# A change to a kernel

A Trainium2 kernel in Tile for eight cores. Each change is traced through the code before it is run; then its result is given, and at the end why.

## The inputs

From the reference program:

~~~python
D_MODEL = 1024
BATCH = 1
SEQ = 1024
DEPTH = 1
D_MIX = D_MODEL
CONV_GROUPS = 4
CONV_WIDTH = D_MIX // 4
CONV_K = 3
SB_HEADS = 6
SB_HEAD_DIM = 64
SB_WIDTH = SB_HEADS * SB_HEAD_DIM
SB_BLOCK = 128
GLA_HEADS = 4
GLA_WIDTH = D_MIX - CONV_WIDTH - SB_WIDTH
GLA_DV = GLA_WIDTH // GLA_HEADS
GLA_DK = GLA_DV // 2
GLA_KEY_WIDTH = GLA_HEADS * GLA_DK
GLA_GATE_RANK = 16
GLA_GATE_NORM = 16.0
GLA_CHUNK = 64
PROJ_SIZES = (CONV_WIDTH, CONV_WIDTH, CONV_WIDTH,
              SB_WIDTH, SB_WIDTH, SB_WIDTH,
              GLA_KEY_WIDTH, GLA_KEY_WIDTH, GLA_WIDTH, GLA_WIDTH, GLA_GATE_RANK)
D_PROJ = 3 * CONV_WIDTH + 3 * SB_WIDTH + 2 * GLA_KEY_WIDTH + 2 * GLA_WIDTH + GLA_GATE_RANK
N_EXPERTS = 16
N_GROUPS = 4
EXPERTS_PER_GROUP = N_EXPERTS // N_GROUPS
TOP_K = 2
D_EXPERT = 512
ALPHA = (2 * DEPTH) ** 0.25
BETA = (8 * DEPTH) ** -0.25
LN_EPS = 1e-5
RMS_EPS = 1e-6
kernel_name = "hybrid_conv_sb_gla_grouped_moe_deepnorm"
_drawn_inputs = setup_float32
def setup_float32(seed: int = 0) -> dict:
    key = jax.random.key(0)
    ks = jax.random.split(key, 20)
    f32 = jnp.float32
    nrm = lambda k, shape, s: jax.random.normal(k, shape, f32) * s
    x = nrm(ks[0], (BATCH, SEQ, D_MODEL), 1.0)
    w_in = nrm(ks[1], (DEPTH, D_MODEL, D_PROJ), D_MODEL ** -0.5)
    conv_w = nrm(ks[2], (DEPTH, CONV_K, CONV_WIDTH), CONV_K ** -0.5)
    conv_b = nrm(ks[3], (DEPTH, CONV_WIDTH), 0.01)
    gla_w_gate2 = nrm(ks[4], (DEPTH, GLA_GATE_RANK, GLA_KEY_WIDTH), GLA_GATE_RANK ** -0.5)
    gla_b_gate = nrm(ks[5], (DEPTH, GLA_KEY_WIDTH), 0.01)
    gla_norm_w = 1.0 + nrm(ks[6], (DEPTH, GLA_DV), 0.01)
    w_out = nrm(ks[7], (DEPTH, D_MIX, D_MODEL), D_MIX ** -0.5 * BETA)
    ln1_g = 1.0 + nrm(ks[8], (DEPTH, D_MODEL), 0.01)
    ln1_b = nrm(ks[9], (DEPTH, D_MODEL), 0.01)
    router_w = nrm(ks[10], (D_MODEL, N_EXPERTS), D_MODEL ** -0.5)
    router_bias = nrm(ks[11], (N_EXPERTS,), 0.01)
    w1 = nrm(ks[12], (DEPTH, N_EXPERTS, D_MODEL, D_EXPERT), D_MODEL ** -0.5)
    w3 = nrm(ks[13], (DEPTH, N_EXPERTS, D_MODEL, D_EXPERT), D_MODEL ** -0.5)
    w2 = nrm(ks[14], (DEPTH, N_EXPERTS, D_EXPERT, D_MODEL), D_EXPERT ** -0.5 * BETA)
    ln2_g = 1.0 + nrm(ks[15], (DEPTH, D_MODEL), 0.01)
    ln2_b = nrm(ks[16], (DEPTH, D_MODEL), 0.01)
    return {"x": x, "w_in": w_in, "conv_w": conv_w, "conv_b": conv_b,
            "gla_w_gate2": gla_w_gate2, "gla_b_gate": gla_b_gate, "gla_norm_w": gla_norm_w,
            "w_out": w_out, "ln1_g": ln1_g, "ln1_b": ln1_b,
            "router_w": router_w, "router_bias": router_bias,
            "w1": w1, "w3": w3, "w2": w2, "ln2_g": ln2_g, "ln2_b": ln2_b}
def setup_float32(seed=0):
    import zlib
    import numpy as np
    out = dict(_drawn_inputs(seed))
    spreads = {}
    factors = {'conv_b': 6.544, 'gla_b_gate': 7.431, 'gla_norm_w': 5.377, 'ln2_g': 5.728, 'ln2_b': 5.715}
    for name, (base, spread) in spreads.items():
        noise = np.random.default_rng([zlib.crc32(name.encode()), seed]).standard_normal(out[name].shape)
        drawn = base * np.exp(spread * noise) if base else spread * noise
        out[name] = __import__('jax').numpy.asarray(drawn.astype(out[name].dtype))
    for name, factor in factors.items():
        out[name] = (out[name] * factor).astype(out[name].dtype)
    return out
def setup_inputs():
    return {k: jnp.asarray(v).astype(jnp.bfloat16) for k, v in setup_float32(0).items()}
~~~

## The kernel

This version passes the check below. Parts that the changes do not touch are left out, as marked.

~~~python
import math
import numpy as np
import ml_dtypes
import concourse.bass as bass
from concourse import mybir
from concourse.libnrt import PhysicalAddress, get_dma_mask_from_physical
from concourse.replica_groups import logical_to_physical_core_id
bf = mybir.dt.bfloat16
f32 = mybir.dt.float32
u32 = mybir.dt.uint32
ALU = mybir.AluOpType
ACT = mybir.ActivationFunctionType
AX = mybir.AxisListType
RG = [list(range(8))]
ALPHA = 2 ** 0.25
CAP = 160
TAIL = CAP - 128
LIM = CAP
SPL = 704
PIECES = [(0, slice(0, 256)), (0, slice(256, 512)), (1, slice(0, 320)), (1, slice(320, 512))]
def input_shard_spec():
    return {}
def _const_table():
# ... lines 24 to 27 left out
    def add(name, a):
        cols[name] = (sum(x.shape[1] for x in parts), a.shape[1])
        parts.append(a.astype(np.float32))
    add("lneg", -(p >= f).astype(np.float32))
    add("oneneg", -np.ones((128, 128)))
    add("rst8", np.broadcast_to(np.tile((np.arange(8) > 0), 2)[None], (128, 16)))
    add("ones", np.ones((128, 128)))
    add("mgla", ((p <= f) & (p // 64 == f // 64)))
    add("slots", np.broadcast_to(np.arange(CAP)[None], (128, CAP)))
    idx = np.zeros((128, 8, 3))
    idx[:, :, 0] = np.arange(128)[:, None]
    idx[:, :, 1] = 128 * np.arange(8)[None]
    idx[:, :, 2] = 1
    add("idx", idx.reshape(128, 24))
    comb = np.zeros((128, 3))
    comb[0:2, 0:2] = 1
    comb[2, 1] = -4096
    comb[3:5, 2] = 1
    add("comb", comb)
    tie = -1e-37 * (np.arange(4)[None, :] < np.arange(4)[:, None]).astype(np.float32)
    add("tie", np.broadcast_to(np.tile(tie.reshape(1, 16), (1, 4)), (128, 64)))
    tbl = np.concatenate(parts, 1)
    return tbl.astype(ml_dtypes.bfloat16), cols
def _diag_table():
    p = np.arange(128)[:, None, None]
    r = np.arange(8)[None, :, None]
    i = np.arange(16)[None, None, :]
    return (p < 8 * i + r).astype(np.float32).astype(ml_dtypes.bfloat16)
def kernel(tc, ins, outs):
    nc = tc.nc
    V, S, P, T, SY = nc.vector, nc.scalar, nc.gpsimd, nc.tensor, nc.sync
# ... lines 59 to 70 left out
    dr = es.enter_context(tc.tile_pool(name="dr", bufs=1, space=bass.MemoryType.DRAM))
    def t(shape, dt, name, **k):
        return sb.tile(shape, dt, name=name, tag=k.pop("tag", name), **k)
    def pt(name, shape=(128, 512), dt=f32, tag="ps", bufs=7):
        return ps.tile(list(shape), dt, name=name, tag=tag, bufs=bufs)
    ET = mybir.EngineType
# ... lines 77 to 84 left out
    SY.dma_start(out=xb[:], in_=x[bass.ds(128 * pid, 128), :])
    ident = idt[:]
    def C(name):
        o, n = ccol[name]
        return ct[:, o:o + n]
# ... lines 90 to 98 left out
    def wl(eng, dst, start, n):
        eng.dma_start(out=dst, in_=w_in[:, :, bass.ds(start, n)])
# ... lines 101 to 110 left out
    SY.dma_start(out=prb[0:32, 2:5], in_=ins["conv_w"][0][:, bass.ds(32 * pid, 32)].rearrange("j p -> p j"),
                 allow_slow_non_contiguous=True)
    SY.dma_start(out=prb[0:32, 5:6], in_=ins["conv_b"][0:1, bass.ds(32 * pid, 32)].rearrange("o p -> p o"))
    for q in range(0, 8, 4):
# ... lines 115 to 127 left out
    def after(ap, j):
        SY.dma_start(out=gate_t[:, 8 * j:8 * j + 8], in_=ap)
    wz = t([128, 512], bf, "wz")
    V.memset(wz[:], 0.0)
    def warm(n, w=512, tag="ps", bufs=7):
        pp = pt("warm", tag=tag, bufs=bufs)
        for j in range(n):
            T.matmul(pp[:, 0:w], lhsT=wz[:, 0:128], rhs=wz[:, 0:w], start=True, stop=True)
    warm(7)
    xbT = t([128, 8, 128], bf, "xbT", tag="sc")
# ... lines 138 to 143 left out
    def own_T(src, dst, name):
        pp = pt(name, (128, 8, 128), bf)
        for k in range(8):
            T.transpose(pp[:, k, :], src[:, 128 * k:128 * k + 128], ident)
        S.copy(out=dst[:, 0:4, :], in_=pp[:, 0:4, :])
        V.tensor_copy(out=dst[:, 4:8, :], in_=pp[:, 4:8, :])
    def own(c, xt_):
        pp = pt(f"own{c}", (128, 3, 128))
        for k in range(8):
            for j in range(3):
                T.matmul(pp[:, j, :], lhsT=wkq[:, c, k, 128 * j:128 * j + 128], rhs=xt_[:, k, :],
                         start=(k == 0 and j == 0), stop=(k == 7), skip_group_check=True)
        return pp
    own_T(xb, xbT, "xbp")
    warm(1)
    pk = own(0, xbT)
    V.tensor_copy(out=kT[:], in_=pk[:])
    pgl = pt("pgl")
    for k in range(8):
        T.matmul(pgl[0:16, 0:128], lhsT=wgl[:, k, :], rhs=xbT[:, k, :], start=(k == 0), stop=(k == 7))
    S.copy(out=gl[:], in_=pgl[0:16, 0:128])
    warm(2)
    own_T(xo, xoT, "xop")
    warm(1)
    pq = own(1, xoT)
    V.tensor_scalar_mul(out=qA[:], in0=pq[:], scalar1=0.125)
    warm(1)
    def proj_half(wt, m, name, hf):
        pp = pt(f"{name}{hf}")
        for k in range(8):
            T.matmul(pp[0:m, :].rearrange("p (b i) -> p b i", b=4), lhsT=wt[:, k, 0:m], rhs=xT[:, k // 4, 4 * hf:4 * hf + 4, k % 4, :],
                     start=(k == 0), stop=(k == 7))
        return pp
    def proj_pair(wt, m, name):
        pps = [pt(f"{name}{hf}") for hf in range(2)]
        for kh in range(2):
            for hf in range(2):
                for k in range(4 * kh, 4 * kh + 4):
                    T.matmul(pps[hf][0:m, :].rearrange("p (b i) -> p b i", b=4), lhsT=wt[:, k, 0:m], rhs=xT[:, kh, 4 * hf:4 * hf + 4, k % 4, :],
                             start=(k == 0), stop=(k == 7))
        return pps
# ... lines 185 to 204 left out
    def values_proj(b):
        pp = pt(f"pV{b}", (128, 2, 192))
        for bb in range(2):
            for k in range(8):
                T.matmul(pp[:, bb, :], lhsT=xT[:, k // 4, b + bb, k % 4, :], rhs=wV[:, k, :],
                         start=(bb == 0 and k == 0), stop=(k == 7), skip_group_check=True)
        return pp
    def values_out(b, pp):
        if b in (2, 4):
            S.copy(out=vall[:, b:b + 2, :], in_=pp[:])
        else:
            V.tensor_copy(out=vall[:, b:b + 2, :], in_=pp[:])
    def zmm(dsts, kb, n):
        for j in range(3):
            for g in range(2):
                T.matmul(dsts[g][:, j, :], lhsT=kA[64 * g:64 * g + 64, kb, j, :],
                         rhs=qA[64 * g:64 * g + 64, j, 128 - n:128], start=(j == 0), stop=False, skip_group_check=True)
    sp = [[None] * 8 for _ in range(2)]
    Q = [[None] * 8 for _ in range(2)]
# ... lines 224 to 233 left out
        V.tensor_tensor(out=sv[:, :, 0:16], in0=sv[:, :, 0:16], in1=dmask[:].to_broadcast((128, 6, 16)), op=ALU.mult)
# ... lines 235 to 245 left out
    e1 = ExitStack()
    cc = e1.enter_context(tc.collective(replica_groups=RG, shared_outs=[glA[:], kA[:], xT[:, 0], xT[:, 1], vA[:]], sems=5))
    n_ = cc.remote_dma_broadcast_einops(kA[:].rearrange("p r j i -> p r (j i)"), kT[:].rearrange("p j i -> p (j i)"), remote_sem=cc.sems[0],
                                        repeat="R p f -> S p R f")
    cc.wait_inc(cc.sems[0], n_, acquire=[kA[:]])
    n_ = cc.remote_dma_broadcast_einops(glA[:], gl[:], remote_sem=cc.sems[1], repeat="R p f -> S p R f")
    cc.wait_inc(cc.sems[1], n_, acquire=[glA[:]])
    P.tensor_copy(out=prm[:], in_=prb[:])
    P.tensor_scalar_mul(out=prm[:, 0:1], in0=prm[:, 0:1], scalar1=-1.0)
    for j in range(3):
        P.tensor_scalar_mul(out=dw[:, j, :], in0=ident[0:32, 0:32], scalar1=prm[0:32, 2 + j:3 + j])
    for hf in range(2):
        n_ = cc.remote_dma_broadcast_einops(xT[:, hf].rearrange("p r k i -> p r (k i)"), xbT[:, 4 * hf:4 * hf + 4, :].rearrange("p k i -> p (k i)"),
                                            remote_sem=cc.sems[2 + hf], repeat="R p f -> S p R f")
        cc.wait_inc(cc.sems[2 + hf], n_, acquire=[xT[:, hf]])
    zstep(7)
    for hf in range(2):
        pp = pt(f"pg{hf}")
        T.matmul(pp[0:48, :], lhsT=wg2[:], rhs=glA[:, 4 * hf:4 * hf + 4, :].rearrange("p b i -> p (b i)"),
                 start=True, stop=True)
        S.activation(out=spg[:, 512 * hf:512 * hf + 512], in_=pp[0:48, :], func=ACT.Softplus, scale=-1.0, bias=prm[0:48, 0:1])
    V.tensor_tensor_scan(out=bc[:], data0=rst[:].rearrange("p c j -> p (c j)"), data1=spg[:], initial=0.0, op0=ALU.mult, op1=ALU.add)
    for kb in (6, 5, 4, 3, 2, 1, 0):
        zstep(kb)
# ... lines 270 to 274 left out
    S.activation(out=E_m[:], in_=bc[:], func=ACT.Exp, scale=1.0 / 16)
    S.activation(out=E_p[:], in_=bc[:], func=ACT.Exp, scale=-1.0 / 16)
    dec = t([112, 16], f32, "dec")
    P.tensor_copy(out=dec[0:48, :], in_=E_p[:].rearrange("p (c j) -> p c j", j=64)[:, :, 63])
    P.tensor_copy(out=dec[64:112, :], in_=E_p[:].rearrange("p (c j) -> p c j", j=64)[:, :, 63])
    gc = proj_pair(wC, 112, "pC")
    w_out = ins["w_out"][0]
    wo1 = t([128, 3, 1024], bf, "wo1")
    wo2 = t([128, 5, 1024], bf, "wo2")
    rwb = t([128, 8, 16], bf, "rwb")
    gbT = t([128, 2, 8], bf, "gbT")
    rbb = t([128, 16], bf, "rbb")
    lnp = t([128, 4, 1024], bf, "lnp")
    lnames = ("ln1_g", "ln1_b", "ln2_g", "ln2_b")
    w1 = t([128, 2, 8, 512], bf, "w1")
    w3 = t([128, 2, 8, 512], bf, "w3")
    w2 = t([128, 2, 4, 1024], bf, "w2")
    wdst = {"w1": w1, "w3": w3, "w2": w2}
    def wload(e, name, part=None):
        sv = ins[name][0][bass.ds(pid + 8 * e, 1)].rearrange("o (k p) f -> p (o k) f", p=128)
        kk = sv.shape[1]
        for q in range(0, kk, kk // 2) if part is None else [part * (kk // 2)]:
            SY.dma_start(out=wdst[name][:, e, q:q + kk // 2, :], in_=sv[:, q:q + kk // 2, :])
    def lnload(j):
        SY.dma_start(out=lnp[:, j, :], in_=ins[lnames[j]][0:1, :].to_broadcast((128, 1024)))
    after(kA[0:1, 0, 0, 0:8], 0)
    SY.dma_start(out=rwb[:], in_=ins["router_w"].rearrange("(k p) e -> p k e", p=128))
    for j, nm in enumerate(("ln1_g", "ln1_b")):
        SY.dma_start(out=gbT[:, j, :], in_=ins[nm][0:1, :].rearrange("o (k p) -> p (o k)", p=128), allow_slow_non_contiguous=True)
    SY.dma_start(out=rbb[:], in_=ins["router_bias"][None, :].to_broadcast((128, 16)))
    SY.dma_start(out=wo1[:], in_=w_out[256:640, :].rearrange("(k p) d -> p k d", p=128))
    for j in range(5):
        src = w_out[640:1024, :].rearrange("(R j d) c -> j R d c", j=3, d=16)[j] if j < 3 else \
            w_out[0:256, :].rearrange("(R j d) c -> j R d c", j=2, d=16)[j - 3]
        SY.dma_start(out=wo2[:, j, :], in_=src)
    lnload(0)
    lnload(1)
    qi = t([112, 1024], bf, "qi")
    ki = t([48, 1024], bf, "ki")
    ke = t([48, 16, 64], bf, "ke")
    keT = t([128, 8, 48], bf, "keT")
    sc = t([128, 8, 128], bf, "sc")
    kvS = t([112, 48, 16], f32, "kvS", tag="f2")
    st = t([112, 48, 16], bf, "st")
    dec0 = t([112, 48, 16], f32, "dec0", tag="f5")
    P.memset(dec0[:, :, 0:1], 0.0)
    P.memset(dec0[32:64, :, 1:16], 0.0)
    for o in (0, 64):
        P.tensor_copy(out=dec0[o:o + 48, :, 1:16], in_=dec[o:o + 48, 1:16].unsqueeze(1).to_broadcast((48, 48, 15)))
    P.memset(kvS[32:64, :, :], 0.0)
    ilT = t([5, 384], bf, "ilT")
    P.memset(ilT[:], 0.0)
    def g_ki(hf, pp):
        sl = slice(512 * hf, 512 * hf + 512)
        V.tensor_tensor(out=ki[:, sl], in0=pp[64:112, :], in1=E_m[:, sl], op=ALU.mult)
        V.tensor_tensor(out=ke[:, 8 * hf:8 * hf + 8, :], in0=ki[:, sl].rearrange("p (c j) -> p c j", j=64),
                        in1=dec[0:48, 8 * hf:8 * hf + 8].unsqueeze(2).to_broadcast((48, 8, 64)), op=ALU.mult)
    def g_qi(hf, pp):
        sl = slice(512 * hf, 512 * hf + 512)
        V.scalar_tensor_tensor(out=qi[0:48, sl], in0=pp[0:48, :], scalar=48 ** -0.5, in1=E_p[:, sl], op0=ALU.mult, op1=ALU.mult)
    def g_keT(hf):
        pp = pt(f"keTp{hf}", (128, 4, 48), bf)
        for b in range(4):
            c = 8 * hf + 2 * b
            T.transpose(pp[:, b, :], ke[:, c:c + 2, :].rearrange("p c j -> p (c j)"), ident[0:48, 0:48])
        V.tensor_copy(out=keT[:, 4 * hf:4 * hf + 4, :], in_=pp[:])
    def g_scores_mm(b4):
        pp = pt(f"sc{b4}", (128, 4, 128))
        for bb in range(4):
            sl = slice(128 * (4 * b4 + bb), 128 * (4 * b4 + bb) + 128)
            T.matmul(pp[:, bb, :], lhsT=ki[:, sl], rhs=qi[0:48, sl], start=True, stop=True, skip_group_check=True)
        return pp
    def g_scores_out(b4, pp):
        V.scalar_tensor_tensor(out=sc[:, 4 * b4:4 * b4 + 4, :], in0=pp[:], scalar=3e38,
                               in1=C("mgla").unsqueeze(1).to_broadcast((128, 4, 128)), op0=ALU.min, op1=ALU.mult)
    def g_qi2():
        P.tensor_copy(out=qi[64:112, :], in_=qi[0:48, :])
    def g_kv(c8):
        pp = [pt(f"kv{c8}{par}", (128, 4, 96)) for par in range(2)]
        for c in range(8 * c8, 8 * c8 + 8):
            o = 64 * (c % 2)
            T.matmul(pp[c % 2][0:48, (c % 8) // 2, :], lhsT=keT[o:o + 64, c // 2, :], rhs=vG[o:o + 64, c // 2, :], start=True, stop=True,
                     skip_group_check=True)
        for par in range(2):
            for half in range(2):
                (V.tensor_copy if par else S.copy)(out=kvS[64 * half:64 * half + 48, :, 8 * c8 + par:8 * c8 + 8:2].rearrange("p e c -> p c e"),
                       in_=pp[par][0:48, :, 48 * half:48 * half + 48])
    def g_chain():
        V.tensor_tensor_scan(out=st[:].rearrange("p e c -> p (e c)"), data0=dec0[:].rearrange("p e c -> p (e c)"),
                             data1=kvS[:].rearrange("p e c -> p (e c)"), initial=0.0, op0=ALU.mult, op1=ALU.add)
    ms = t([128, 8], f32, "ms")
    o2 = t([128, 8, 96], f32, "o2", tag="f2")
    yg0 = t([128, 8, 48], f32, "yg0")
    yg = t([128, 8, 48], bf, "yg")
    ymg = t([48, 8, 128], bf, "ymg", tag="rst")
    def g_og():
        pps = [pt(f"og{half}", (128, 8, 48)) for half in range(2)]
        for half in range(2):
            for b in range(8):
                T.matmul(pps[half][:, b, :], lhsT=sc[:, b, :], rhs=vG[:, b, 48 * half:48 * half + 48], start=(b == 0), stop=False,
                         skip_group_check=True)
        for c in range(1, 16):
            o = 64 * (c % 2)
            for half in range(2):
                ph = slice(64 * half, 64 * half + 48)
                T.matmul(pps[half][o:o + 64, c // 2, :], lhsT=qi[ph, 64 * c:64 * c + 64], rhs=st[ph, :, c - 1],
                         start=False, stop=(c >= 14), skip_group_check=True)
        return pps
    def g_norm(pp):
        for half in (1, 0):
            S.activation(out=o2[:, :, 48 * half:48 * half + 48], in_=pp[half][:], func=ACT.Square)
        V.tensor_reduce(out=ms[:], in_=o2[:], axis=AX.X, op=ALU.add)
        V.tensor_tensor(out=yg0[:], in0=pp[0][:], in1=sg[:], op=ALU.mult)
        S.activation(out=ms[:], in_=ms[:], func=ACT.Ln, scale=1.0 / 96, bias=eps6[:, 0:1])
        S.activation(out=ms[:], in_=ms[:], func=ACT.Exp, scale=-0.5)
    def g_scale(hf):
        hs = slice(4 * hf, 4 * hf + 4)
        V.tensor_tensor(out=yg[:, hs, :], in0=yg0[:, hs, :], in1=ms[:, hs].unsqueeze(2).to_broadcast((128, 4, 48)), op=ALU.mult)
    def g_fin(hf):
        pp = pt(f"ygT{hf}", (48, 4, 128), bf)
        for bb in range(4):
            T.transpose(pp[:, bb, :], yg[:, 4 * hf + bb, :], ident)
        src = pp[:].rearrange("p b (i r) -> p r (b i)", r=8)
        (S.copy if hf else V.tensor_copy)(out=ymg[:, :, 64 * hf:64 * hf + 64], in_=src)
    hb = t([64, 1024], f32, "hb", tag="f0")
    u = t([32, 1026], bf, "u")
# ... lines 401 to 403 left out
    def c_in(hf, pp):
        sl = slice(512 * hf, 512 * hf + 512)
        S.copy(out=hb[:, sl], in_=pp[0:64, :])
        V.tensor_tensor(out=u[:, 2 + 512 * hf:514 + 512 * hf], in0=pp[64:96, :], in1=hb[0:32, sl], op=ALU.mult)
    def c_taps(hf):
        pp = pt(f"cv{hf}")
        for j in range(3):
            T.matmul(pp[0:32, :], lhsT=dw[:, j, :], rhs=u[:, 2 - j + 512 * hf:514 - j + 512 * hf], start=(j == 0), stop=(j == 2))
        return pp
    def c_out(hf, pp):
        V.scalar_tensor_tensor(out=ymc[:, :, 64 * hf:64 * hf + 64].rearrange("p r i -> p i r"), in0=pp[0:32, :].rearrange("p (i r) -> p i r", r=8),
                               scalar=prm[0:32, 5:6], in1=hb[32:64, 512 * hf:512 * hf + 512].rearrange("p (i r) -> p i r", r=8),
                               op0=ALU.add, op1=ALU.mult)
    po = ps.tile([128, 3, 128], f32, name="po", tag="po", bufs=1)
    aT = {}
    def weights(kb):
        n = 128 - 16 * kb
        wps = [pt(f"w{g}{kb}", (128, 3, n)) for g in range(2)]
        zmm(wps, kb, n)
        for g in range(2):
            T.matmul(wps[g][:], lhsT=C("lneg"), rhs=sp[g][kb], start=False, stop=(kb == 7), skip_group_check=True)
            if kb < 7:
                T.matmul(wps[g][:, :, 16:n], lhsT=C("oneneg"), rhs=Q[g][kb], start=False, stop=True, skip_group_check=True)
            a_ = sb.tile([128, 3, n], bf, name=f"aT{g}{kb}", tag=f"aT{g}", bufs=5)
            S.activation(out=a_[:], in_=wps[g][:], func=ACT.Exp)
            aT[g, kb] = a_
    def amask(kb):
        for g in range(2):
            a_ = aT[g, kb]
            V.scalar_tensor_tensor(out=a_[:, :, 0:16], in0=a_[:, :, 0:16], scalar=2.0, in1=dmask[:].to_broadcast((128, 3, 16)),
                                   op0=ALU.min, op1=ALU.mult)
    def values(kb):
        n = 128 - 16 * kb
        for j in range(3):
            for g in range(2):
                hh = 2 * j + g
                T.matmul(po[64 * g:64 * g + 64, j, 128 - n:128],
                         lhsT=vA[:, kb, :, :].rearrange("p r c -> p (r c)")[:, 64 * hh:64 * hh + 64], rhs=aT[g, kb][:, j, :],
                         start=(kb == 0 and j == 0), stop=(kb == 7), skip_group_check=True)
    def ke_all():
        g_ki(0, gc[0])
        g_ki(1, gc[1])
# ... lines 446 to 450 left out
        P.tensor_tensor(out=gw[:, j], in0=rwb[:], in1=gbT[:, j, :].unsqueeze(2).to_broadcast((128, 8, 16)), op=ALU.mult)
    idf = t([128, 128], f32, "idf")
    P.tensor_copy(out=idf[:], in_=ident)
    onf = t([128, 128], f32, "onf")
    P.memset(onf[:], 1.0)
# ... lines 456 to 458 left out
    V.tensor_reduce(out=gws[:], in_=gw[:].rearrange("p j k e -> p j e k"), axis=AX.X, op=ALU.add)
# ... lines 460 to 465 left out
    cs = pt("cs")
    T.matmul(cs[:, 0:32], lhsT=onf[:], rhs=gws[:].rearrange("p j e -> p (j e)"), start=True, stop=True)
    g_qi2()
    ir = t([128, 2, 8, 5], bf, "ir")
    for e in range(2):
        P.tensor_copy(out=ir[:, e, :, 0:3], in_=C("idx").rearrange("p (r c) -> p r c", c=3))
    amask(0)
    amask(1)
# ... lines 474 to 476 left out
    values_out(6, values_proj(6))
    n_ = cc.remote_dma_broadcast_einops(vA[:], vall[:, :, 0:48], remote_sem=cc.sems[4], repeat="R p t c -> S p t R c")
    cc.wait_inc(cc.sems[4], n_, acquire=[vA[:]])
    e1.close()
    after(vA[0:1, 0, 0, 0:8], 5)
    wload(0, "w1")
    wload(0, "w3")
    P.tensor_scalar_max(out=th[:], in0=vall[:, :, 144:192], scalar1=-43.0)
    P.tensor_copy(out=nw[:], in_=nwb[:])
    P.tensor_tensor(out=sg[:], in0=vall[:, :, 144:192], in1=nw[:].unsqueeze(1).to_broadcast((128, 8, 48)), op=ALU.mult)
    g_kv(0)
    g_kv(1)
    S.activation(out=th[:], in_=th[:], func=ACT.Exp, scale=-1.0)
    S.activation(out=th[:], in_=th[:], func=ACT.Ln, bias=eps6[:, 2:3])
    S.activation(out=th[:], in_=th[:], func=ACT.Exp, scale=-1.0)
    P.tensor_tensor(out=sg[:], in0=sg[:], in1=th[:], op=ALU.mult)
    g_chain()
    css = t([128, 32], f32, "css")
    V.tensor_copy(out=css[:], in_=cs[:, 0:32])
    gwc = t([128, 8, 16], f32, "gwc")
    V.scalar_tensor_tensor(out=gwc[:], in0=css[:, 0:16].unsqueeze(1).to_broadcast((128, 8, 16)), scalar=-1.0 / 1024, in1=gw[:, 0], op0=ALU.mult, op1=ALU.add)
    gwh = t([128, 8, 2, 16], bf, "gwh")
    V.tensor_copy(out=gwh[:, :, 0, :], in_=gwc[:])
    V.tensor_tensor(out=gwh[:, :, 1, :], in0=gwc[:], in1=gwh[:, :, 0, :], op=ALU.subtract)
# ... lines 501 to 521 left out
    amask(4)
    with tc.collective(replica_groups=RG, shared_outs=[ya[:]], sems=2) as cc:
        a = cc.remote_dma_broadcast_einops(ya[:, 3:5, :], ymc[:], remote_sem=cc.sems[0], rearrange="R (j d) S f -> S (R d) j f", sizes={"d": 16})
        b_ = cc.remote_dma_broadcast_einops(ya[:, 0:3, :], ymg[:], remote_sem=cc.sems[1], rearrange="R (j d) S f -> S (R d) j f", sizes={"d": 16})
        cc.wait_inc(cc.sems[0], a, acquire=[ya[:, 3:5, :]])
        cc.wait_inc(cc.sems[1], b_, acquire=[ya[:, 0:3, :]])
    weights(5)
    values(3)
# ... lines 530 to 540 left out
    V.tensor_copy(out=ys[:], in_=po[:])
# ... lines 542 to 549 left out
    for hf in range(2):
        sl = slice(512 * hf, 512 * hf + 512)
        for k in (3, 4, 0, 1, 2):
            T.matmul(mix[hf][:], lhsT=ya[:, k, :], rhs=wo2[:, k, sl], start=(k == 3), stop=False)
        for k in range(3):
            T.matmul(mix[hf][:], lhsT=ys[:, k, :], rhs=wo1[:, k, sl], start=False, stop=(k == 2))
        V.scalar_tensor_tensor(out=x1[:, sl], in0=xo[:, sl], scalar=ALPHA, in1=mix[hf][:], op0=ALU.mult, op1=ALU.add)
        V.bn_stats(out=stats[:, hf, :], in_=x1[:, sl])
    def rstd_of(mvt, rstd, st_):
        V.bn_aggr(out=mvt[:], in_=st_[:].rearrange("p a s -> p (a s)"))
        rstd_act(mvt, rstd)
    def rstd_act(mvt, rstd):
        S.activation(out=rstd[:], in_=mvt[:, 1:2], func=ACT.Ln, bias=eps6[:, 1:2])
        S.activation(out=rstd[:], in_=rstd[:], func=ACT.Exp, scale=-0.5)
    def ln_half(src, mvt, rstd, g, b, dst, sl):
        V.scalar_tensor_tensor(out=src[:, sl], in0=src[:, sl], scalar=mvt[:, 0:1], in1=lnp[:, g, sl], op0=ALU.subtract, op1=ALU.mult)
        V.scalar_tensor_tensor(out=dst[:, sl], in0=src[:, sl], scalar=rstd[:, 0:1], in1=lnp[:, b, sl], op0=ALU.mult, op1=ALU.add)
    rstd1 = t([128, 1], f32, "rstd1")
    nmr = t([128, 1], f32, "nmr")
# ... lines 569 to 571 left out
        pp = pt(f"x1T{hf}", (128, 4, 128))
# ... lines 573 to 576 left out
    for hf in range(2):
        ks = slice(4 * hf, 4 * hf + 4)
        S.copy(out=tT[:, 0, ks, :], in_=tps[hf][:])
        if hf == 0:
            V.bn_aggr(out=mv[:], in_=stats[:].rearrange("p a s -> p (a s)"))
        else:
            rstd_act(mv, rstd1)
        V.tensor_tensor(out=tT[:, 1, ks, :], in0=tps[hf][:], in1=tT[:, 0, ks, :], op=ALU.subtract)
    pl = pt("pl")
    n_ = 0
    for k in range(8):
        for (a_, b_) in ((0, 0), (0, 1), (1, 0)):
            T.matmul(pl[:, 0:16], lhsT=tT[:, a_, k, :], rhs=gwh[:, k, b_, :], start=(n_ == 0), stop=(n_ == 23))
            n_ += 1
    warm(18)
    x1b = t([128, 1024], bf, "x1b", tag="f5")
    xn = t([128, 1024], bf, "xn", tag="ymc")
    V.scalar_tensor_tensor(out=nmr[:], in0=mv[:, 0:1], scalar=-1.0, in1=rstd1[:], op0=ALU.mult, op1=ALU.mult)
    S.activation(out=xn[:, SPL:1024], in_=x1[:, SPL:1024], func=ACT.Identity, scale=rstd1[:, 0:1], bias=nmr[:, 0:1])
    P.tensor_tensor(out=x1b[:, SPL:1024], in0=xn[:, SPL:1024], in1=lnp[:, 0, SPL:1024], op=ALU.mult)
    P.tensor_tensor(out=x1b[:, SPL:1024], in0=x1b[:, SPL:1024], in1=lnp[:, 1, SPL:1024], op=ALU.add)
    lg = t([128, 16], f32, "lg")
    V.scalar_tensor_tensor(out=lg[:], in0=pl[:, 0:16], scalar=rstd1[:, 0:1], in1=css[:, 16:32], op0=ALU.mult, op1=ALU.add)
    score = t([128, 16], f32, "score")
    S.activation(out=score[:], in_=lg[:], func=ACT.Exp, scale=-1.0)
    S.activation(out=xn[:, 0:SPL], in_=x1[:, 0:SPL], func=ACT.Identity, scale=rstd1[:, 0:1], bias=nmr[:, 0:1])
    x1d = dr.tile([8, 128, 1024], bf, name="x1d")
    V.tensor_scalar_add(out=score[:], in0=score[:], scalar1=1.0)
    V.reciprocal(out=score[:], in_=score[:])
    sel = t([128, 4, 4], f32, "sel")
    V.tensor_tensor(out=sel[:].rearrange("p g e -> p (g e)"), in0=score[:], in1=rbb[:], op=ALU.add)
    tie = C("tie").rearrange("p (g i j) -> p g i j", g=4, i=4)
    def rank(src, n, name):
        gt = t([128, n, 4, 4], f32, name + "gt")
        rk = t([128, n, 4], f32, name + "rk")
        si = src.unsqueeze(3).to_broadcast((128, n, 4, 4))
        sj = src.unsqueeze(2).to_broadcast((128, n, 4, 4))
        V.tensor_tensor(out=gt[:], in0=sj, in1=si, op=ALU.subtract)
        V.tensor_tensor(out=gt[:], in0=gt[:], in1=tie[:, 0:n], op=ALU.is_gt)
        V.tensor_reduce(out=rk[:], in_=gt[:], axis=AX.X, op=ALU.add)
        return rk
    rk = rank(sel[:], 4, "re")
    top = t([128, 4, 4], f32, "top")
    tsel = t([128, 4, 4], f32, "tsel")
    V.scalar_tensor_tensor(out=tsel[:], in0=rk[:], scalar=1.5, in1=sel[:], op0=ALU.is_lt, op1=ALU.mult)
    gs = t([128, 1, 4], f32, "gs")
    V.tensor_reduce(out=gs[:].rearrange("p o g -> p (o g)"), in_=tsel[:], axis=AX.X, op=ALU.add)
    V.tensor_scalar(out=top[:], in0=rk[:], scalar1=1.5, scalar2=None, op0=ALU.is_lt)
    rg = rank(gs[:], 1, "rg")
    V.scalar_tensor_tensor(out=top[:], in0=rg[:].rearrange("p o g -> p (o g)").unsqueeze(2).to_broadcast((128, 4, 4)), scalar=0.5, in1=top[:],
                           op0=ALU.is_lt, op1=ALU.mult)
    gate = t([128, 16], f32, "gate")
    gsum = t([128, 1], f32, "gsum")
    V.scalar_tensor_tensor(out=gate[:], in0=top[:].rearrange("p g e -> p (g e)"), scalar=1.0, in1=score[:], op0=ALU.mult, op1=ALU.mult,
                           accum_out=gsum[:])
    V.reciprocal(out=gsum[:], in_=gsum[:])
    gsnd = t([128, 8, 2, 2], f32, "gsnd")
    V.tensor_scalar_mul(out=gsnd[:, :, :, 0].rearrange("p s e -> p e s"), in0=gate[:].rearrange("p (e s) -> p e s", e=2), scalar1=gsum[:, 0:1])
    V.tensor_copy(out=gsnd[:, :, :, 1].rearrange("p s e -> p e s"), in_=top[:].rearrange("p g e -> p (g e)").rearrange("p (e s) -> p e s", e=2))
    ga_ = t([128, 8, 4], f32, "ga_")
    with tc.collective(replica_groups=RG, shared_outs=[ga_[:], x1d[:]], sems=2) as cc:
        a1 = cc.remote_dma_broadcast_einops(x1d[:][:, :, SPL:1024], x1b[:, SPL:1024], remote_sem=cc.sems[1], repeat="R p f -> S R p f")
        a = cc.remote_dma_broadcast_einops(ga_[:], gsnd[:].rearrange("p s e c -> p s (e c)"), remote_sem=cc.sems[0], rearrange="R p S c -> S p R c")
        cc.wait_inc(cc.sems[0], a, acquire=[ga_[:]])
        V.tensor_tensor(out=x1b[:, 0:SPL], in0=xn[:, 0:SPL], in1=lnp[:, 0, 0:SPL], op=ALU.mult)
        V.tensor_tensor(out=x1b[:, 0:SPL], in0=x1b[:, 0:SPL], in1=lnp[:, 1, 0:SPL], op=ALU.add)
        a2 = cc.remote_dma_broadcast_einops(x1d[:][:, :, 0:SPL], x1b[:, 0:SPL], remote_sem=cc.sems[1], repeat="R p f -> S R p f")
        cc.wait_inc(cc.sems[1], a1 + a2, acquire=[x1d[:]])
    G = ga_[:].rearrange("p r (e c) -> p e r c", e=2)
    mk = t([128, 2, 8], bf, "mk")
    V.tensor_copy(out=mk[:], in_=G[:, :, :, 1])
    ydr = [dr.tile([1024, 512], bf, name=f"ydr{hf}") for hf in range(2)]
    inc = t([128, 2, 8], bf, "inc")
    V.tensor_tensor_scan(out=inc[:].rearrange("p e r -> p (e r)"), data0=C("rst8"), data1=mk[:].rearrange("p e r -> p (e r)"), initial=0.0,
                         op0=ALU.mult, op1=ALU.add)
    nmk = t([128, 16], bf, "nmk")
    V.tensor_scalar(out=nmk[:], in0=mk[:].rearrange("p e r -> p (e r)"), scalar1=-4096.0, scalar2=4096.0, op0=ALU.mult, op1=ALU.add)
    pp = pt("pos")
    T.matmul(pp[:, 0:16], lhsT=C("lneg"), rhs=mk[:].rearrange("p e r -> p (e r)"), start=True, stop=False)
    T.matmul(pp[:, 0:16], lhsT=C("ones"), rhs=inc[:].rearrange("p e r -> p (e r)"), start=False, stop=False)
    T.matmul(pp[:, 0:16], lhsT=ident, rhs=nmk[:], start=False, stop=True)
    V.tensor_copy(out=ir[:, :, :, 3], in_=G[:, :, :, 0])
    V.tensor_tensor(out=ir[:, :, :, 4], in0=G[:, :, :, 0], in1=ir[:, :, :, 3], op=ALU.subtract)
    pC_ = pt("cnt")
    T.matmul(pC_[0:1, 0:16], lhsT=C("ones")[:, 0:1], rhs=inc[:].rearrange("p e r -> p (e r)"), start=True, stop=True)
    pos = t([128, 16], f32, "pos")
    V.tensor_copy(out=pos[:], in_=pp[:, 0:16])
    pA_ = pt("il", (128, 2, CAP))
    warm(1)
    oh = t([128, 2, 8, CAP], bf, "oh", tag="vA")
    oha = t([128, 2, CAP], f32, "oha", tag="f6")
    owner = "VVVVSVPVVVPVSVVP"
    pairs = [(e, r) for e in range(2) for r in range(8)]
    na = 0
    for (e, r), w_ in zip(pairs, owner):
        if w_ == "S":
            S.activation(out=oha[:, na, :], in_=C("slots")[:, 0:CAP], func=ACT.Abs, scale=-1.0, bias=pos[:, 8 * e + r:8 * e + r + 1])
            S.activation(out=oh[:, e, r, :], in_=oha[:, na, :], func=ACT.Relu, scale=-1.0, bias=eps6[:, 2:3])
            na += 1
        else:
            (P if w_ == "P" else V).tensor_scalar(
                out=oh[:, e, r, :], in0=C("slots")[:, 0:CAP], scalar1=pos[:, 8 * e + r:8 * e + r + 1], scalar2=None, op0=ALU.is_equal)
    for n_, (e, r) in enumerate(pairs):
        T.matmul(pA_[0:5, e, :], lhsT=ir[:, e, r, :], rhs=oh[:, e, r, :], start=(n_ == 0), stop=(r == 7), skip_group_check=True)
    pI_ = pt("ilt", (128, 4, 8))
    V.tensor_copy(out=ilT[:, 0:256].rearrange("p (e s) -> p e s", e=2), in_=pA_[0:5, :, 0:128])
    S.copy(out=ilT[:, 256:256 + 2 * TAIL].rearrange("p (e s) -> p e s", e=2), in_=pA_[0:5, :, 128:CAP])
    warm(1)
    for j in range(3):
        T.matmul(pI_[:, j, 0:3], lhsT=ilT[:, 128 * j:128 * j + 128], rhs=C("comb")[0:5, :], start=(j == 0), stop=True, skip_group_check=True)
    def lists(src, n, sfx):
        gts = t([128, n], f32, "gts" + sfx)
        gi = t([128, n], u32, "gi" + sfx)
        il = t([128, n, 5], f32, "il" + sfx)
        V.tensor_copy(out=il[:], in_=src[:, :, 0:5])
        V.tensor_tensor(out=gi[:], in0=il[:, :, 0], in1=il[:, :, 1], op=ALU.add)
        rowf = t([128, n], f32, "rowf" + sfx)
        V.scalar_tensor_tensor(out=rowf[:], in0=il[:, :, 2], scalar=-4096.0, in1=il[:, :, 0], op0=ALU.mult, op1=ALU.add)
        si = t([128, n], u32, "si" + sfx)
        V.scalar_tensor_tensor(out=si[:], in0=rowf[:], scalar=4096.0, in1=il[:, :, 1], op0=ALU.add, op1=ALU.add)
        V.tensor_tensor(out=gts[:], in0=il[:, :, 3], in1=il[:, :, 4], op=ALU.add)
        return gi, si, gts
    gi = t([128, 3], u32, "gi")
    si = t([128, 3], u32, "si")
    gts = t([128, 3], f32, "gts")
    V.tensor_copy(out=gi[:], in_=pI_[:, 0:3, 0])
    V.tensor_scalar_add(out=si[:], in0=pI_[:, 0:3, 1], scalar1=4096.0)
    V.tensor_copy(out=gts[:], in_=pI_[:, 0:3, 2])
    thr = t([1, 8], f32, "thr")
    nr = t([1, 1], u32, "nr")
    nrf = t([1, 1], f32, "nrf")
    mxc = t([1, 1], f32, "mxc")
    V.tensor_reduce(out=mxc[:], in_=pC_[0:1, 0:16], axis=AX.X, op=ALU.max)
    V.tensor_scalar(out=thr[:], in0=C("idx")[0:1, :].rearrange("p (r c) -> p r c", c=3)[:, :, 1], scalar1=float(LIM), scalar2=mxc[:, 0:1],
                    op0=ALU.add, op1=ALU.is_lt)
    V.tensor_reduce(out=nrf[:], in_=thr[:], axis=AX.X, op=ALU.add)
    V.tensor_copy(out=nr[:], in_=nrf[:])
    warm(14)
    posr = t([128, 16], f32, "posr")
    V.tensor_scalar_add(out=posr[:], in0=pos[:], scalar1=-float(LIM))
    V.scalar_tensor_tensor(out=x1[:], in0=x1[:], scalar=mv[:, 0:1], in1=lnp[:, 0, :], op0=ALU.subtract, op1=ALU.mult)
    x1rows = x1d[:].rearrange("r p f -> (r p) f")
    S.preload_act_table_set("silu_and_others")
    xeT = t([128, 2, 8, CAP], bf, "xeT", tag="wo1")
    xes = {}
    for j in (0, 2, 1):
        xe = t([128, 1024], bf, f"xe{j}", tag=("wV", "kT", "sc")[j])
        m = 128 if j < 2 else 2 * TAIL
        P.indirect_dma_start(out=xe[0:m, :], out_offset=None, in_=x1rows,
                             in_offset=bass.IndirectOffsetOnAxis(ap=gi[0:m, j:j + 1], axis=0))
        xes[j] = xe
    zt = t([128, 1024], bf, "zt")
    P.memset(zt[:], 0.0)
    fin = t([128, 8, 1024], bf, "fin", tag="big0")
    P.memset(fin[:], 0.0)
# ... lines 732 to 738 left out
    def dispatch(j):
        m = 128 if j < 2 else 2 * TAIL
        pps = [pt(f"xeT{j}{i}", (128, 4, 128), bf) for i in range(2)]
        for k in range(8):
            T.transpose(pps[k // 4][:, k % 4, 0:m], xes[j][0:m, 128 * k:128 * k + 128], ident[0:m, 0:m])
        for i, copy in enumerate((V.tensor_copy, S.copy)):
            if j < 2:
                copy(out=xeT[:, j, 4 * i:4 * i + 4, 0:128], in_=pps[i][:])
            else:
                copy(out=xeT[:, :, 4 * i:4 * i + 4, 128:CAP], in_=pps[i][:, :, 0:m].rearrange("p k (e s) -> p e k s", e=2))
    hT = t([128, 2, 4, CAP], bf, "hT", tag="vall")
    def hidden(e, f):
        p1 = pt(f"h1{e}{f}")
        p3 = pt(f"h3{e}{f}")
        for k in range(8):
            T.matmul(p1[:, 0:CAP], lhsT=w1[:, e, k, 128 * f:128 * f + 128], rhs=xeT[:, e, k, :], start=(k == 0), stop=(k == 7))
        for k in range(8):
            T.matmul(p3[:, 0:CAP], lhsT=w3[:, e, k, 128 * f:128 * f + 128], rhs=xeT[:, e, k, :], start=(k == 0), stop=(k == 7))
        si_ = sb.tile([128, CAP], f32, name=f"sl{e}{f}", tag="sl", bufs=2)
        S.activation(out=si_[:], in_=p1[:, 0:CAP], func=ACT.Silu)
        V.tensor_tensor(out=hT[:, e, f, :], in0=si_[:], in1=p3[:, 0:CAP], op=ALU.mult)
    ovf = t([128, 8192], bf, "ovf", tag="big1")
    xeT2 = ovf[:, 0:2048].rearrange("p (e k s) -> p e k s", e=2, k=8)
# ... lines 762 to 767 left out
    def more():
        pp = pt("ilr", (128, 2, 5))
        for e in range(2):
            for r in range(8):
                V.tensor_scalar(out=oh[:, e, r, 0:128], in0=C("slots")[:, 0:128], scalar1=posr[:, 8 * e + r:8 * e + r + 1], scalar2=None,
                                op0=ALU.is_equal)
                T.matmul(pp[:, e, :], lhsT=oh[:, e, r, 0:128], rhs=ir[:, e, r, :], start=(e == 0 and r == 0), stop=(r == 7), skip_group_check=True)
        gi2, si2, gts2 = lists(pp[:], 2, "r")
        V.tensor_scalar_add(out=posr[:], in0=posr[:], scalar1=-128.0)
        for e in range(2):
# ... lines 778 to 780 left out
            for k in range(8):
                T.transpose(pp[:, k, :], xe2[:, e, 128 * k:128 * k + 128], ident)
            V.tensor_copy(out=xeT2[:, e], in_=pp[:])
            p1 = pt("h1r")
# ... lines 785 to 791 left out
            for f in range(4):
                T.transpose(pp[:, f, :], h2[:, 128 * f:128 * f + 128], ident)
            V.tensor_copy(out=hT2[:, e], in_=pp[:])
            for hf in range(2):
                sl = slice(512 * hf, 512 * hf + 512)
                pp = pt("yr")
                for f in range(4):
                    T.matmul(pp[:], lhsT=hT2[:, e, f, :], rhs=w2[:, e, f, sl], start=(f == 0), stop=(f == 3))
                V.tensor_scalar_mul(out=ye2[:, e, sl], in0=pp[:], scalar1=gts2[:, e:e + 1])
                P.indirect_dma_start(out=ydr[hf][:], out_offset=bass.IndirectOffsetOnAxis(ap=si2[:, e:e + 1], axis=0),
                                     in_=ye2[:, e, sl], in_offset=None, bounds_check=1023, oob_is_err=False)
    with tc.If(nrv > 0):
        with tc.For_i(0, nrv, 1):
# ... lines 805 to 809 left out
    for f in range(1, 4):
        hidden(0, f)
    V.scalar_tensor_tensor(out=x1[:], in0=x1[:], scalar=rstd1[:, 0:1], in1=lnp[:, 1, :], op0=ALU.mult, op1=ALU.add)
    for f in range(4):
        hidden(1, f)
# ... lines 815 to 819 left out
    def expert_out(j, hf):
        m = 128 if j < 2 else 2 * TAIL
        pp = pt(f"y{j}{hf}")
        sl = slice(512 * hf, 512 * hf + 512)
        for f in range(4):
            if j < 2:
                T.matmul(pp[:], lhsT=hT[:, j, f, 0:128], rhs=w2[:, j, f, sl], start=(f == 0), stop=(f == 3))
            else:
                for e in range(2):
                    T.matmul(pp[TAIL * e:TAIL * e + TAIL, :], lhsT=hT[:, e, f, 128:CAP], rhs=w2[:, e, f, sl], start=(f == 0), stop=(f == 3),
                             skip_group_check=True)
        if (j + hf) % 2:
            S.activation(out=ye[j][0:m, sl], in_=pp[0:m, :], func=ACT.Copy, scale=gts[0:m, j:j + 1])
        else:
            V.tensor_scalar_mul(out=ye[j][0:m, sl], in0=pp[0:m, :], scalar1=gts[0:m, j:j + 1])
    def scatter(j, hf):
        m = 128 if j < 2 else 2 * TAIL
        i = P.indirect_dma_start(out=ydr[hf][:], out_offset=bass.IndirectOffsetOnAxis(ap=si[0:m, j:j + 1], axis=0),
                                 in_=ye[j][0:m, 512 * hf:512 * hf + 512], in_offset=None, bounds_check=1023, oob_is_err=False)
        i = getattr(i, "ins", i)
        for (o, h2) in scat:
            if h2 == hf:
                tc.declare_no_dep(i, o, reason="the rows of different slots are distinct")
        scat.append((i, hf))
    x2 = t([128, 1024], f32, "x2", tag="f0")
    with tc.collective(replica_groups=RG, shared_outs=[yin[0], yin[1]], sems=4) as cc:
        def send(q, after_=None):
            hf, cs_ = PIECES[q]
            a = cc.remote_dma_broadcast_einops(yin[hf][:, :, cs_], ydr[hf][:, cs_], remote_sem=cc.sems[q], rearrange="R (S p) f -> S p R f")
            if after_ is not None:
                tc.add_manual_dep(cc.last_trigger.ins, after_.name,
                                  mybir.DependencyInfo(mybir.DependencyClass.Sync, mybir.DependencyReason.DATA),
                                  reason="the descriptors of the last scatter go first")
            cc.wait_inc(cc.sems[q], a, acquire=[yin[hf][:, :, cs_]])
        for hf in range(2):
            for j in (2, 0, 1):
# ... lines 856 to 870 left out
    for q in range(4):
        hf, cs_ = PIECES[q]
        sl = slice(512 * hf + cs_.start, 512 * hf + cs_.stop)
        n = cs_.stop - cs_.start
        pp = pt(f"cmb{q}")
        for r in range(8):
            T.matmul(pp[:, 0:n], lhsT=ident, rhs=yin[hf][:, r, cs_], start=(r == 0), stop=(r == 7))
        V.scalar_tensor_tensor(out=x2[:, sl], in0=x1[:, sl], scalar=ALPHA, in1=pp[:, 0:n], op0=ALU.mult, op1=ALU.add)
        V.bn_stats(out=stats2[:, q, :], in_=x2[:, sl])
# ... lines 880 to 882 left out
    rstd_of(mv2, rstd2, stats2)
    quarters = [slice(256 * q, 256 * q + 256) for q in range(4)]
    with tc.collective(replica_groups=RG, shared_outs=[fin[:]], sems=4) as cc:
        for sl in quarters:
            ln_half(x2, mv2, rstd2, 2, 3, ob, sl)
        for arm in tc.SwitchCoreId([ET.Pool], n=128):
# ... lines 889 to 892 left out
            if rank == 0:
                cc.wait_entry_barrier(synchronizes=[fin[:]])
                for q, sl in enumerate(quarters):
                    cc.wait_inc(cc.sems[q], sum(m.bit_count() for m in masks[1:]), acquire=[fin[:, :, sl]])
            else:
                for q, sl in enumerate(quarters):
                    cc.remote_dma(fin[:, rank, sl], ob[:, sl], remote_sem=cc.sems[q], pid=root.pnc, routing_id=root.rid,
                                  dma_engine_mask=masks[rank])
    ov = out.rearrange("(i r) d -> i r d", r=8)
    SY.dma_start(out=ov[:, 0, 0:512], in_=ob[:, 0:512])
    for q, sl in enumerate(quarters):
# ... lines 904 to 908 left out
~~~

## The check

Each version is built for the chip and then run in the instruction-level simulator with its race detector on. The run must end, and the outputs must be finite and agree with the reference within bounds. A version can fail by a data race, a semaphore race, a deadlock, NaN or inf, wrong values, a read of memory that it has not written, or a refusal by the build. The simulator fills memory that was never written with NaN and refuses most reads of bytes that still belong to an earlier tile. Tile gives a tile its slot at its first write; tiles of one tag take their slots in the order in which the code first writes them, while other ready work may be reordered; a deadlock over slots is found when the kernel is built. The race detector takes semaphore waits and drains, with what follows from them, as order. Queue order serves between TensorE's matmuls and transposes, except in the row-tile case below; on another engine it does not order a compute instruction's write after an earlier compute instruction's read, whatever the distance. It also counts as data races, when nothing orders them, two engines on one PSUM bank and 32-partition quadrant, reads included; two matmuls from different row tiles of one tiling mode into one bank and quadrant; and two Pool instructions in which different Q7 cores both read or both write the same 16 partitions, the cores being counted from each operand's start partition. A wait on an engine's compute instruction covers its earlier compute instructions. Most reads of SBUF or PSUM bytes last written under another tensor's name are refused, padding included.

## Change 1, to the kernel above

~~~diff
--- before.py
+++ after.py
@@ -322,7 +322,7 @@
     for o in (0, 64):
         P.tensor_copy(out=dec0[o:o + 48, :, 1:16], in_=dec[o:o + 48, 1:16].unsqueeze(1).to_broadcast((48, 48, 15)))
     P.memset(kvS[32:64, :, :], 0.0)
-    ilT = t([5, 384], bf, "ilT")
+    ilT = t([5, 2, CAP], bf, "ilT")
     P.memset(ilT[:], 0.0)
     def g_ki(hf, pp):
         sl = slice(512 * hf, 512 * hf + 512)
@@ -626,42 +626,43 @@
     V.scalar_tensor_tensor(out=top[:], in0=rg[:].rearrange("p o g -> p (o g)").unsqueeze(2).to_broadcast((128, 4, 4)), scalar=0.5, in1=top[:],
                            op0=ALU.is_lt, op1=ALU.mult)
     gate = t([128, 16], f32, "gate")
+    gsnd = t([128, 8, 2, 2], f32, "gsnd")
     gsum = t([128, 1], f32, "gsum")
     V.scalar_tensor_tensor(out=gate[:], in0=top[:].rearrange("p g e -> p (g e)"), scalar=1.0, in1=score[:], op0=ALU.mult, op1=ALU.mult,
                            accum_out=gsum[:])
+    V.tensor_copy(out=gsnd[:, :, :, 1].rearrange("p s e -> p e s"), in_=top[:].rearrange("p g e -> p (g e)").rearrange("p (e s) -> p e s", e=2))
     V.reciprocal(out=gsum[:], in_=gsum[:])
-    gsnd = t([128, 8, 2, 2], f32, "gsnd")
     V.tensor_scalar_mul(out=gsnd[:, :, :, 0].rearrange("p s e -> p e s"), in0=gate[:].rearrange("p (e s) -> p e s", e=2), scalar1=gsum[:, 0:1])
-    V.tensor_copy(out=gsnd[:, :, :, 1].rearrange("p s e -> p e s"), in_=top[:].rearrange("p g e -> p (g e)").rearrange("p (e s) -> p e s", e=2))
     ga_ = t([128, 8, 4], f32, "ga_")
     with tc.collective(replica_groups=RG, shared_outs=[ga_[:], x1d[:]], sems=2) as cc:
         a1 = cc.remote_dma_broadcast_einops(x1d[:][:, :, SPL:1024], x1b[:, SPL:1024], remote_sem=cc.sems[1], repeat="R p f -> S R p f")
+        P.tensor_tensor(out=x1b[:, 0:SPL], in0=xn[:, 0:SPL], in1=lnp[:, 0, 0:SPL], op=ALU.mult)
         a = cc.remote_dma_broadcast_einops(ga_[:], gsnd[:].rearrange("p s e c -> p s (e c)"), remote_sem=cc.sems[0], rearrange="R p S c -> S p R c")
         cc.wait_inc(cc.sems[0], a, acquire=[ga_[:]])
-        V.tensor_tensor(out=x1b[:, 0:SPL], in0=xn[:, 0:SPL], in1=lnp[:, 0, 0:SPL], op=ALU.mult)
-        V.tensor_tensor(out=x1b[:, 0:SPL], in0=x1b[:, 0:SPL], in1=lnp[:, 1, 0:SPL], op=ALU.add)
-        a2 = cc.remote_dma_broadcast_einops(x1d[:][:, :, 0:SPL], x1b[:, 0:SPL], remote_sem=cc.sems[1], repeat="R p f -> S R p f")
-        cc.wait_inc(cc.sems[1], a1 + a2, acquire=[x1d[:]])
+        for sl in (slice(0, SPL // 2), slice(SPL // 2, SPL)):
+            V.tensor_tensor(out=x1b[:, sl], in0=x1b[:, sl], in1=lnp[:, 1, sl], op=ALU.add)
+            a1 += cc.remote_dma_broadcast_einops(x1d[:][:, :, sl], x1b[:, sl], remote_sem=cc.sems[1], repeat="R p f -> S R p f")
+        cc.wait_inc(cc.sems[1], a1, acquire=[x1d[:]])
     G = ga_[:].rearrange("p r (e c) -> p e r c", e=2)
     mk = t([128, 2, 8], bf, "mk")
-    V.tensor_copy(out=mk[:], in_=G[:, :, :, 1])
     ydr = [dr.tile([1024, 512], bf, name=f"ydr{hf}") for hf in range(2)]
     inc = t([128, 2, 8], bf, "inc")
-    V.tensor_tensor_scan(out=inc[:].rearrange("p e r -> p (e r)"), data0=C("rst8"), data1=mk[:].rearrange("p e r -> p (e r)"), initial=0.0,
-                         op0=ALU.mult, op1=ALU.add)
-    nmk = t([128, 16], bf, "nmk")
-    V.tensor_scalar(out=nmk[:], in0=mk[:].rearrange("p e r -> p (e r)"), scalar1=-4096.0, scalar2=4096.0, op0=ALU.mult, op1=ALU.add)
+    for e in range(2):
+        V.tensor_tensor_scan(out=inc[:, e, :], data0=C("rst8")[:, 0:8], data1=G[:, e, :, 1], initial=0.0, op0=ALU.mult, op1=ALU.add)
+    V.tensor_copy(out=mk[:], in_=G[:, :, :, 1])
+    nmk = t([128, 2, 8], bf, "nmk")
+    V.tensor_scalar(out=nmk[:], in0=G[:, :, :, 1], scalar1=-4096.0, scalar2=4096.0, op0=ALU.mult, op1=ALU.add)
     pp = pt("pos")
-    T.matmul(pp[:, 0:16], lhsT=C("lneg"), rhs=mk[:].rearrange("p e r -> p (e r)"), start=True, stop=False)
-    T.matmul(pp[:, 0:16], lhsT=C("ones"), rhs=inc[:].rearrange("p e r -> p (e r)"), start=False, stop=False)
-    T.matmul(pp[:, 0:16], lhsT=ident, rhs=nmk[:], start=False, stop=True)
+    T.matmul(pp[:, 0:16], lhsT=C("ones"), rhs=inc[:].rearrange("p e r -> p (e r)"), start=True, stop=False)
+    T.matmul(pp[:, 0:16], lhsT=C("lneg"), rhs=mk[:].rearrange("p e r -> p (e r)"), start=False, stop=False)
+    T.matmul(pp[:, 0:16], lhsT=ident, rhs=nmk[:].rearrange("p e r -> p (e r)"), start=False, stop=True)
     V.tensor_copy(out=ir[:, :, :, 3], in_=G[:, :, :, 0])
     V.tensor_tensor(out=ir[:, :, :, 4], in0=G[:, :, :, 0], in1=ir[:, :, :, 3], op=ALU.subtract)
     pC_ = pt("cnt")
     T.matmul(pC_[0:1, 0:16], lhsT=C("ones")[:, 0:1], rhs=inc[:].rearrange("p e r -> p (e r)"), start=True, stop=True)
     pos = t([128, 16], f32, "pos")
     V.tensor_copy(out=pos[:], in_=pp[:, 0:16])
-    pA_ = pt("il", (128, 2, CAP))
+    pA_ = [pt(f"il{e}") for e in range(2)]
     warm(1)
     oh = t([128, 2, 8, CAP], bf, "oh", tag="vA")
     oha = t([128, 2, CAP], f32, "oha", tag="f6")
@@ -677,13 +678,15 @@
             (P if w_ == "P" else V).tensor_scalar(
                 out=oh[:, e, r, :], in0=C("slots")[:, 0:CAP], scalar1=pos[:, 8 * e + r:8 * e + r + 1], scalar2=None, op0=ALU.is_equal)
     for n_, (e, r) in enumerate(pairs):
-        T.matmul(pA_[0:5, e, :], lhsT=ir[:, e, r, :], rhs=oh[:, e, r, :], start=(n_ == 0), stop=(r == 7), skip_group_check=True)
+        T.matmul(pA_[e][0:5, 0:CAP], lhsT=ir[:, e, r, :], rhs=oh[:, e, r, :], start=(r == 0), stop=(r == 7))
     pI_ = pt("ilt", (128, 4, 8))
-    V.tensor_copy(out=ilT[:, 0:256].rearrange("p (e s) -> p e s", e=2), in_=pA_[0:5, :, 0:128])
-    S.copy(out=ilT[:, 256:256 + 2 * TAIL].rearrange("p (e s) -> p e s", e=2), in_=pA_[0:5, :, 128:CAP])
+    S.copy(out=ilT[:, 0, :], in_=pA_[0][0:5, 0:CAP])
+    V.tensor_copy(out=ilT[:, 1, :], in_=pA_[1][0:5, 0:CAP])
     warm(1)
-    for j in range(3):
-        T.matmul(pI_[:, j, 0:3], lhsT=ilT[:, 128 * j:128 * j + 128], rhs=C("comb")[0:5, :], start=(j == 0), stop=True, skip_group_check=True)
+    for e in range(2):
+        T.matmul(pI_[:, e, 0:3], lhsT=ilT[:, e, 0:128], rhs=C("comb")[0:5, :], start=(e == 0), stop=True, skip_group_check=True)
+    for e in range(2):
+        T.matmul(pI_[TAIL * e:TAIL * e + TAIL, 2, 0:3], lhsT=ilT[:, e, 128:CAP], rhs=C("comb")[0:5, :], start=False, stop=True, skip_group_check=True)
     def lists(src, n, sfx):
         gts = t([128, n], f32, "gts" + sfx)
         gi = t([128, n], u32, "gi" + sfx)
~~~

### Trace

1. The hunks in the diff's order.
 - `ilT` goes from `[5, 384]` to `[5, 2, CAP]`, which is `[5, 2, 160]`, bf16. The memset stays.
 - `gsnd` is created earlier, and its channel 1 copy from `top` moves before the reciprocal.
 - In the collective, the first multiply on `x1b[:, 0:SPL]` moves from Vector to Pool, and sits before the `ga_` send. The add and its send are split into two pieces of 352 columns on `cc.sems[1]`.
 - The scan into `inc` is done per `e` straight from `G`. `mk` is copied later, and `nmk` becomes `[128, 2, 8]` computed from `G`. The `ones` matmul now leads the group in `pos`.
 - `pA_` becomes two tiles of tag `ps` (7 slots), `il0` and `il1`.
 - The `pA_` matmuls go to one bank per expert. `ilT` is filled by one Scalar copy and one Vector copy.
 - The `pI_` matmuls become two of M=128 and two of M=32 at partitions `TAIL * e`.

2. `gsnd`. Channel 1 is written by `V.tensor_copy(out=gsnd[:, :, :, 1]...` from `top`, which the preceding `scalar_tensor_tensor` with `op1=ALU.mult` has finalised. Channel 0 is written after `V.reciprocal(out=gsum[:]...)`. Both halves are written before `cc.remote_dma_broadcast_einops(ga_[:], gsnd[:]...)`, so all 32 values per partition are set. Nothing changes in value.

3. Pool multiply. Is `P.tensor_tensor(out=x1b[:, 0:SPL], in0=xn[:, 0:SPL], in1=lnp[:, 0, 0:SPL]...)` legal, and are its inputs written? All three operands are SBUF, so Pool's lack of a PSUM port does not matter. `xn[:, 0:SPL]` is written by the `ACT.Identity` activation over `x1[:, 0:SPL]`; `lnp[:, 0]` comes from `lnload(0)`. Every operand starts at partition 0, so each Q7 core keeps to its own 16 partitions, also next to the earlier Pool operations on `x1b[:, SPL:1024]`. The send counted in `a1` reads columns 704 to 1023, while this write covers 0 to 703: disjoint.

4. Split send. The trips are `slice(0, 352)` and `slice(352, 704)`. Each add reads the Pool product (a cross-engine dependency for which Tile emits the wait) and writes in place; each send reads exactly the slice just added. Could `cc.sems[1]` be met by a wrong set of increments? `a1` sums three counts: the tail send, then two halves. The only wait on that semaphore is `cc.wait_inc(cc.sems[1], a1, acquire=[x1d[:]])`, for the full total, so no subset satisfies it. Columns 0–351, 352–703 and 704–1023 cover `x1d` once each.

5. Scan. Trip e=0: `data0=C("rst8")[:, 0:8]`, which by `(np.arange(8) > 0)` is 0,1,1,1,1,1,1,1, `data1=G[:, 0, :, 1]`, giving a running count over r. Trip e=1 uses the same eight factors with `initial=0.0`. The old 16-long scan reset at column 8 through its 0 factor, so the values match. `data1` is fp32 with step 4 elements and `data0` is bf16; the Trainium skill says the Vector engine computes in fp32 and converts streams, so the mixture is no arithmetic issue. The output `inc` is bf16 as before, with counts up to 8, exact. `nmk` takes 0 or 4096, exact in bf16.

6. Group `pos`. The `ones` matmul has `start=True`, then `lneg` and `ident` have `start=False`, all over `pp[:, 0:16]`. The terms are integers summed in fp32, so order does not alter the sum. `mk` is written by its copy before `lneg` reads it, and Tile orders that. `pos` and `cnt` keep their values.

7. PSUM slots. Around this place live tiles are `pos` (freed after `V.tensor_copy(out=pos[:]...)`), `cnt` (until `mxc`), `il0`, `il1`, a `warm` tile, and `ilt`. That is at most six of seven, and none of them waits for a later one. `pl` and the earlier tiles have had their last reads. No slot cycle is seen.

8. `il` accumulation. For e=0, r=0 starts `il0` and r=7 stops it; e=1 does the same in `il1`. Rows 0–4, columns 0–159 are written in each. `S.copy` reads bank `il0`, `V.tensor_copy` reads bank `il1`: separate banks, so even simultaneous reads do not collide, and a matmul into `il1` during the read of `il0` is in another bank. All of `ilT` (5 × 2 × 160) is then written.

9. `pI_` tile, shape `(128, 4, 8)`. Matmul e=0: lhsT `ilT[:, 0, 0:128]`, M=128, writes `pI_[0:128, 0, 0:3]` with `start=True`, clearing the bits in the bank's four quadrants. Matmul e=1 writes `pI_[0:128, 1, 0:3]`, columns 8–10, bits clear, overwrite. Then for j=2: e=0 writes partitions 0–31, `[.., 2, 0:3]`, columns 16–18, and e=1 writes partitions 32–63, since `TAIL` is 160 − 128 = 32. Each is exactly one quadrant, with clear bits, hence an overwrite. The K=5 operands start at partition 0 in all four, so there is one row tile, and output starts 0 and 32 are legal column tiles. Values for the 64 tail slots: slot 32e+s holds `ilT[:, e, 128+s]`, as the old packed columns 256 to 319 did.

10. Who writes `pI_[64:128, 2, 0:3]`? Previously `ilT[:, 128 * j:128 * j + 128]` for j=2 took columns 256 to 383; columns 320 to 383 held zeros from `P.memset(ilT[:], 0.0)`, and the matmul wrote zeros into partitions 64 to 127. Now the two M=32 matmuls stop at partition 63. The `start=True` matmul clears status bits there, not data: by the Trainium skill's PSUM page only bits are cleared and unwritten bytes keep their old data.

11. Who reads those bytes? The lines after `lists` are unchanged: `V.tensor_copy(out=gi[:], in_=pI_[:, 0:3, 0])`, `V.tensor_scalar_add(out=si[:], in0=pI_[:, 0:3, 1]...)` and `V.tensor_copy(out=gts[:], in_=pI_[:, 0:3, 2])`. Each takes all 128 partitions and the middle index 0, 1 and 2. So the `gi` copy reads partitions 64–127 at fp32 column 16, `si` column 17, `gts` column 18, none of which was written under the name `ilt`.

12. Does the later restriction to m=64 save it? `gi[0:m, j:j + 1]` with `m = 2 * TAIL` limits the gather, and `si`, `gts` are limited to `0:m` likewise. That limits the use of the results, not the PSUM reads, which have already run. The slot belongs to tag `ps`, which has been recycled by full-bank tiles such as `warm` and the projections, so the bytes hold an earlier tile's data (NaN if somehow never written). The check refuses either read.

13. Weighing. Steps 2 to 9 show no race, stall or build fault in the printed lines. The unwritten `pI_[64:128, 2, 0:3]` is read on every schedule, first by the `gi` copy, well before any output is formed. Wrong values or NaN would need the read to be let through. The forecast is that the run stops at that read as a read of memory still holding another tile's data.

Verdict before the run: it reads memory that it has not written, or goes out of bounds (chance of passing: 4 in 100).

### Result

The version read memory that it had not written, or went out of bounds.

~~~text
concourse.bass_interp.WorkerFailure: Worker process crashed during simulation: 1 (exit code 1), 2 (exit code 1), 3 (exit code 1), 4 (exit code 1), 5 (exit code 1), 6 (exit code 1), 7 (exit code 1)
Worker 1 raised RuntimeError: Attempt to read data for psum tensor ilt_1172 (id: 85) accessed memory that's potentially conflicting with
- warm_1042 (line 75, id: 79)
(The other workers' errors are in this exception's `raised`, and on stderr.)
~~~

## Trying a fix

Steps 10 to 12 found this: `ilt_1172` is `pI_`, and `warm_1042` is the earlier `ps` tile whose bytes remain on partitions 64 to 127. A repair can write those cells. One zero matmul restores them and keeps the three full-height copies unchanged.

~~~diff
--- before.py
+++ after.py
@@ -686,4 +686,5 @@
     for e in range(2):
         T.matmul(pI_[:, e, 0:3], lhsT=ilT[:, e, 0:128], rhs=C("comb")[0:5, :], start=(e == 0), stop=True, skip_group_check=True)
+    T.matmul(pI_[:, 2, 0:3], lhsT=wz[0:5, 0:128], rhs=C("comb")[0:5, :], start=False, stop=False, skip_group_check=True)
     for e in range(2):
         T.matmul(pI_[TAIL * e:TAIL * e + TAIL, 2, 0:3], lhsT=ilT[:, e, 128:CAP], rhs=C("comb")[0:5, :], start=False, stop=True, skip_group_check=True)
~~~

The added matmul writes zeros to columns 16 to 18 of all 128 partitions, whose bits are clear. The two tail matmuls then add onto zero on partitions 0 to 63, so their values stand. `wz` is already zero and live, no slot is added, and every operand starts at row 0, hence one row tile. What remains is a fault in the split send or the Pool multiply that the early stop hid; the trace found none. Chance of passing: 85 in 100.

The patched version passed the check.

The run confirms that the zero matmul cures the read and that the rest of the change passes with it; the patched version was not run on a chip. The cells are given zeros, as in the kernel before the change, so every byte that the three copies read is now written under the name of `pI_`. No printed line uses the copies' results on these rows, so the added matmul sets only padding. The cost is one more matmul, and the two tail matmuls now add onto zeros instead of overwriting. No other printed place shows this slip.

## Why change 1 failed

The rule is the check's: most reads of SBUF or PSUM bytes last written under another tensor's name are refused, these copies' among them, whether or not the values are used later. Before the change the trip j=2 took `ilT[:, 256:384]`, whose last 64 columns were zero from `P.memset(ilT[:], 0.0)`, so its matmul wrote all 128 partitions.

On a chip (not run) the stale values would land only in rows that `gi[0:m, j:j + 1]`, `si[0:m, ...]` and `gts[0:m, ...]` with `m = 2 * TAIL` exclude, so only the checker objects.

The trace in hindsight. The forecast was right. Steps 10 and 11 decided it, and step 12 correctly separated the limited use from the full read; its naming of `warm` as a likely previous holder is confirmed by the message. Which of the three reads was refused the message does not name.

Step 7's claims that `pl` and the earlier tiles had had their last reads, and that no slot cycle exists, were not counted tile by tile; the patched version, which keeps `il0` and `il1`, settles that no slot deadlock arises. It also bears out the trace on the split send, the Pool multiply, the per-expert scans and the column tiles at partitions 0 and 32, in the simulator only.

To carry over. When one matmul that filled a whole PSUM slice, padding included, is replaced by narrower ones, compare the partitions now written with the partitions every later copy reads, not with those finally used.
